# A change to a kernel

A Trainium2 kernel in raw Bass. Each change is traced through the code before it is run; then its result is given, and at the end why.

## The inputs

From the reference program:

~~~python
D_MODEL = 1024
BATCH = 1
SEQ = 1024
DEPTH = 1
GLA_HEADS = 4
GLA_DK = 64
GLA_DV = 128
GLA_RANK = 16
GLA_GATE_TEMP = 16.0
GLA_CHUNK = 64
GLA_WIDTH = GLA_HEADS * GLA_DV
DIFF_HEADS = 4
DIFF_DH = 64
DIFF_DV = 2 * DIFF_DH
DIFF_WIDTH = DIFF_HEADS * DIFF_DV
Q_BLOCK = 128
MIX_WIDTH = GLA_WIDTH + DIFF_WIDTH
REL_BUCKETS = 32
REL_MAX_DIST = 128
D_FF = 2816
CONV_WIDTH = 3
N_MOD = 6
EPS = 1e-6
IN_SIZES = (
    GLA_HEADS * GLA_DK,
    GLA_HEADS * GLA_DK,
    GLA_WIDTH,
    GLA_WIDTH,
    GLA_RANK,
    GLA_RANK,
    DIFF_HEADS * 2 * DIFF_DH,
    DIFF_HEADS * 2 * DIFF_DH,
    DIFF_WIDTH,
)
IN_TOTAL = sum(IN_SIZES)
_first_inputs = first_inputs
_narrow_inputs = first_inputs
DEPTH_2 = 2
GRID_W = 64
CTX_LEN = 256
MIX_WIDTH_2 = D_MODEL
S5_WIDTH = (3 * MIX_WIDTH_2) // 4
FNET_WIDTH = MIX_WIDTH_2 - S5_WIDTH
S5_H = 16
S5_GROUPS = S5_WIDTH // S5_H
S5_P = 64
FNET_GROUPS = 4
FNET_GW = FNET_WIDTH // FNET_GROUPS
POOL_WIDTH = MIX_WIDTH_2 // 2
CONV_K = 3
def setup_inputs(seed=0):
    out = dict(first_inputs(seed))
    for name, value in second_inputs(seed + 1).items():
        if name != "x":
            out[name + "_2"] = value
    return out
def setup_inputs(seed=0):
    import zlib
    import numpy as np
    out = dict(_drawn_inputs(seed))
    spreads = {}
    factors = {'diff_lambda_q1': 30.656,
     'diff_lambda_q2': 8.0,
     'ctx_2': 64.0,
     'c_ctx_2': 64.0,
     'norm_g_2': 8.0,
     'ada_b_2': 3.869,
     's5_lam_re_2': 64.0,
     's5_lam_im_2': 37.728,
     's5_log_step_2': 58.92,
     's5_b_re_2': 49.072,
     's5_b_im_2': 43.24,
     's5_c_re_2': 53.624,
     's5_c_im_2': 50.536,
     's5_d_2': 7.824,
     's5_glu_w_2': 2.905,
     's5_glu_b_2': 42.532,
     'pool_scale_2': 41.186,
     'final_g_2': 8.005}
    for name, (base, spread) in spreads.items():
        noise = np.random.default_rng([zlib.crc32(name.encode()), seed]).standard_normal(out[name].shape)
        drawn = base * np.exp(spread * noise) if base else spread * noise
        out[name] = __import__('jax').numpy.asarray(drawn.astype(out[name].dtype))
    for name, factor in factors.items():
        out[name] = (out[name] * factor).astype(out[name].dtype)
    return out
~~~

## The kernel

This version passes the check below. Parts that the changes do not touch are left out, as marked.

~~~python
import numpy as np
import concourse.bass as bass
from concourse import mybir
from contextlib import ExitStack
F32 = mybir.dt.float32
F32R = mybir.dt.float32r
ACT = mybir.ActivationFunctionType
ALU = mybir.AluOpType
P = 128
D = 1024
L = 1024
KD = D // P
# ... lines 13 to 17 left out
DK = 64
# ... lines 19 to 28 left out
K5 = S5W // P
# ... lines 30 to 63 left out
def in_pairs(engine, n, body, after_first=lambda: None):
# ... lines 65 to 68 left out
    if n >= 4:
        with engine.Fori(1, n // 2) as turn:
# ... lines 71 to 82 left out
class Streams:
    def __init__(self, nc, ctx):
        self.staged = [ctx.enter_context(nc.sbuf_tensor(f"w_staged{s}", [P, D], F32)) for s in range(2)]
        self.hi = [ctx.enter_context(nc.sbuf_tensor(f"w_hi{s}", [P, D], F32R)) for s in range(2)]
        self.lo = [ctx.enter_context(nc.sbuf_tensor(f"w_lo{s}", [P, D], F32R)) for s in range(2)]
        self.loaded = [ctx.enter_context(nc.semaphore(f"w_loaded{s}")) for s in range(2)]
        self.hi_ready = ctx.enter_context(nc.semaphore("w_hi_ready"))
        self.split = ctx.enter_context(nc.semaphore("w_split"))
        self.done = ctx.enter_context(nc.semaphore("strip_done"))
        self.evacuated = ctx.enter_context(nc.semaphore("strip_evacuated"))
        self.loads = [0, 0]
        self.ready = 0
        self.late = False
        self.strips = 0
        self.taken = 0
def project(nc, st, name, weights, n, kb, rhs_hi, rhs_lo, tokens, evacuator, evacuate, store=None, before=(), beside=None, stats=None,
            after=None, ahead=(), tail=None, late=False, early=0, vector_low=False, warm=0):
    base, loads, taken, ready = st.strips, tuple(st.loads), st.taken, st.ready
    pieces = [(a, min(BANK, tokens - a)) for a in range(0, tokens, BANK)]
    banks = len(pieces)
    second_late = st.late
    units = [weights[i] for i in range(n)] + list(ahead)
    widths = [w.shape[-1] for w in units]
# ... lines 106 to 111 stand in the diff
            def load(i):
                if i >= 2:
                    sp.wait_ge(st.split, base + i - 1)
                sp.dma_start(st.staged[i % 2][:, 0:widths[i]], units[i]).then_inc(st.loaded[i % 2], 16)
            def begin():
                if beside is not None:
                    beside.first(sp)
                for b in before:
                    b.sync(sp)
                    if b is lead:
                        for i in range(ready, ready + early):
                            load(i)
                if beside is not None:
                    beside.sync(sp)
            def put(i):
                if store.back is not None and i:
                    take_back(i - 1)
                sp.wait_ge(st.evacuated, taken + i + 1)
                sp.dma_start(store.to(i), store.places[i % 2][:, 0:tokens]).then_inc(store.stored[i % 2], 16)
            def take_back(i):
                sp.wait_ge(store.stored[i % 2], 16 * (i // 2) + 16)
                store.back(sp, i)
            if ready:
                begin()
            for i in range(ready + early, len(units)):
                load(i)
                if i == 1:
                    begin()
                if store is not None and 2 <= i < n:
                    put(i - 2)
            if store is not None:
# ... lines 143 to 149 stand in the diff
                engine.wait_ge(store.stored[i % 2], 16 * (i // 2))
            evacuate(i, i % 2, ps[i % 2][:, 0:tokens]).then_inc(st.evacuated, 1)
        @block.scalar
        def _(act):
# ... lines 154 to 164 left out
            def settle(i):
                if evacuator == "scalar":
                    take_out(act, i)
                if stats is not None:
# ... lines 169 to 172 left out
            for b in before:
                if b is lead and second_late:
# ... lines 175 to 177 left out
            for i in range(2, n):
                high(i)
                if beside is not None:
                    beside.scalar(act, i)
                settle(i - 2)
            for i in range(n, n + 2):
                if stats is not None and i == n + 1:
# ... lines 185 to 195 stand in the diff
                for b in before:
                    b.gpsimd(pool)
            if second_late:
                pool.wait_ge(st.split, base + 2)
            for i in () if vector_low else range(ready, len(units) - (late or stats is not None) if len(ahead) else n):
# ... lines 201 to 206 left out
                if beside is not None:
                    beside.gpsimd(pool, i)
        @block.vector
        def _(dve):
# ... lines 211 to 216 left out
            for b in before:
                if b is lead and second_late:
# ... lines 219 to 221 left out
                if b is lead and beside is not None:
# ... lines 223 to 233 left out
            for i in range(n):
                if stats is not None and i == n - 1:
                    last_strip()
                    if beside is not None:
                        beside.vector(dve, i)
                    break
# ... lines 240 to 243 left out
                if beside is not None:
                    beside.vector(dve, i)
                if after is not None:
                    dve.wait_ge(st.evacuated, taken + i + 1)
                    after(dve, i)
                if stats is not None:
                    stats.adds(dve, [i])
        @block.tensor
        def _(pe):
            def products(i, k, pieces=pieces):
                for part, (w, r) in enumerate(((st.hi, rhs_hi), (st.hi, rhs_lo), (st.lo, rhs_hi))):
# ... lines 255 to 262 stand in the diff
            pe.wait_ge(st.split, base + 1)
            for k in range(kb + LAG):
                if k < kb:
                    lead.reached(pe, k)
                    if k == 0 and lead.halved:
                        pe.wait_ge(lead.nm.half_split, lead.half0 + 1)
                        products(0, 0, pieces[:1])
                    pe.wait_ge(lead.nm.split, lead.split0 + k + 1)
                    products(0, k, pieces[1:] if k == 0 and lead.halved else pieces)
                if k == LAG:
                    pe.wait_ge(st.split, base + 2)
                if k >= LAG:
                    products(1, k - LAG)
# ... lines 276 to 281 stand in the diff
                stats.last_sums(pe)
    st.strips += n
    st.taken += n
    st.ready = len(ahead)
    st.late = late
    st.loads = [loads[0] + 16 * ((n + 1) // 2), loads[1] + 16 * (n // 2)]
def odd_mixer(nc, g, st, rhs_hi, rhs_lo, odd, proj, before, ahead):
    S = 4
# ... lines 290 to 295 left out
    base, loads, taken = st.strips, tuple(st.loads), st.taken
# ... lines 297 to 300 left out
    with ExitStack() as ctx:
# ... lines 302 to 352 left out
        def _(pe):
            def products(i, k):
                for part, (w, r) in enumerate(((st.hi, rhs_hi), (st.hi, rhs_lo), (st.lo, rhs_hi))):
                    for a in range(0, L, BANK):
                        last = nc.tensor.matmul(ps[i % 2][:, a:a + BANK], w[i % 2][:, k * P:(k + 1) * P], r[:, k, a:a + BANK],
                                                start=(k == 0 and part == 0), stop=(k == KD - 1 and part == 2))
                if k == KD - 1:
                    last.then_inc(st.done, 1)
# ... lines 361 to 372 left out
            for k in range(KD + LAG):
# ... lines 374 to 378 left out
                elif k < KD:
                    pe.wait_ge(before.nm.split, before.split0 + k + 1)
                    products(0, k)
                if k >= LAG:
                    products(1, k - LAG)
            for i in range(2, n):
# ... lines 385 to 389 left out
                for k in range(KD):
                    products(i, k)
# ... lines 392 to 446 left out
    st.ready = len(ahead)
    st.late = True
# ... lines 449 to 458 stand in the diff
        self.squared = ctx.enter_context(nc.semaphore("norm_squared"))
        self.added = ctx.enter_context(nc.semaphore("norm_added"))
        self.summed = ctx.enter_context(nc.semaphore("norm_summed"))
        self.rooted = ctx.enter_context(nc.semaphore("norm_rooted"))
        self.inverted = ctx.enter_context(nc.semaphore("norm_inverted"))
# ... lines 464 to 500 left out
class InverseRms(Part):
    def __init__(self, nc, g, nm, ctx, name, x, kb, tokens, rstd=None, psum=None, squares=None, acc=None, cols=None, halved=False):
        self.nc, self.g, self.nm, self.x, self.kb = nc, g, nm, x, kb
        self.tiles = tokens // P
        self.sq = squares
        if squares is None:
            self.sq = [ctx.enter_context(nc.sbuf_tensor(f"sq_{name}{s}", [P, tokens], F32))[:, :] for s in range(2)]
        self.acc = acc
        if acc is None:
            self.acc = ctx.enter_context(nc.sbuf_tensor(f"acc_{name}", [P, tokens], F32))[:, :]
        self.rstd, self.in_sbuf, self.placed0 = rstd, rstd is not None, nm.n_placed
        nm.n_placed += self.in_sbuf
        if cols is None:
            cols = ctx.enter_context(nc.sbuf_tensor(f"rms_cols_{name}", [P, whole_lines(tokens // P)], F32))[:, 0:tokens // P]
        self.cols = cols
        if psum is None:
            psum = ctx.enter_context(nc.psum_tensor(f"ps_{name}", [P, -(-tokens // BANK) * BANK], F32))
        self.ps = psum
        if rstd is None:
            self.rstd = psum[:, 0:tokens]
        self.strips0, self.added0, self.n0, self.half0, self.halved = nm.n_strips, nm.n_added, nm.n_norms, nm.n_half_out, halved
        self.warm = halved
        nm.n_strips += kb
        nm.n_added += kb - halved
# ... lines 525 to 533 left out
    def last_squares(self, act, out):
        k = self.kb - 1
# ... lines 536 to 543 left out
    def adds(self, dve, ks=None):
        nc, nm = self.nc, self.nm
        for k in range(self.kb) if ks is None else ks:
# ... lines 547 to 552 left out
    def mean(self, dve, ps=None):
        dve.wait_ge(self.nm.summed, self.n0 + 1)
        self.nc.vector.tensor_scalar(self.cols[:, :], (self.ps if ps is None else ps)[:, 0:self.tiles], 1.0 / (self.kb * P), EPS,
# ... lines 556 to 564 left out
    def last_sums(self, pe):
        k = self.kb - 1
# ... lines 567 to 575 left out
    def sums(self, pe):
        pe.wait_ge(self.nm.added, self.added0 + self.kb)
# ... lines 578 to 589 left out
    def scalar(self, act):
        self.squares(act, range(self.kb))
# ... lines 592 to 600 left out
class ScaleSplit(Part):
    def __init__(self, nc, g, nm, ctx, name, x, kb, weight, scale, shift, hi, lo, rstd, t, halved=False):
        self.nc, self.g, self.nm, self.x, self.kb, self.t, self.rstd = nc, g, nm, x, kb, t, rstd
        self.gain = ctx.enter_context(nc.sbuf_tensor(f"gain_{name}", [P, whole_lines(kb)], F32))[:, 0:kb]
        self.weight, self.scale, self.shift, self.hi, self.lo = weight, scale, shift, hi, lo
        self.split0, self.gain0, self.scaled0 = nm.n_split, nm.n_gains, nm.n_scaled
        self.half0, self.halved = nm.n_half_split, halved
        self.half_scaled0 = nm.n_half_scaled
        nm.n_half_scaled += halved
        nm.n_half_split += halved
        nm.n_split += kb
        nm.n_gains += 1
        nm.n_scaled += kb
# ... lines 614 to 616 left out
    def apply(self, dve):
        nc, nm, t = self.nc, self.nm, self.t
        for k in range(self.kb + 1):
# ... lines 620 to 628 left out
            if k < self.kb:
# ... lines 630 to 640 left out
    def scalar(self, act):
# ... lines 642 to 646 left out
        for k in range(self.halved, self.kb):
            act.wait_ge(self.nm.scaled, self.scaled0 + k + 1)
            self.nc.scalar.activation(self.hi[:, k, :], self.t[k % 2], ACT.Identity, bias=self.shift[:, k:k + 1]).then_inc(self.nm.hi_ready, 1)
class RunningRms(InverseRms):
    def __init__(self, nc, g, nm, ctx, name, x, kb, tokens, psum, squares, cols=None):
        super().__init__(nc, g, nm, ctx, name, x, kb, tokens, None, psum, squares, squares[0], cols)
        self.warm = True
        nm.n_strips, nm.n_added = self.strips0, self.added0
        self.squared = ctx.enter_context(nc.semaphore(f"squared_{name}"))
        self.counted = ctx.enter_context(nc.semaphore(f"counted_{name}"))
# ... lines 657 to 660 left out
    def count(self, pe, k):
        pe.wait_ge(self.squared, k + 1)
        for j in range(self.tiles):
            last = self.nc.tensor.matmul(self.ps[:, j:j + 1], self.sq[k % len(self.sq)][:, j * P:(j + 1) * P], self.g.ones[:, 0:1],
                                         start=(k == 0 and j == 0), stop=(k == self.kb - 1 and j == self.tiles - 1))
        last.then_inc(self.counted if k < self.kb - 1 else self.nm.summed, 1)
class NormaliseSplit(Part):
    def __init__(self, nc, g, nm, ctx, name, x, kb, weight, scale, shift, hi, lo, rms, t, summed=False, inverted=False, also=None):
        self.nm, self.rms, self.summed, self.inverted, self.also = nm, rms, summed, inverted, also
        self.split = ScaleSplit(nc, g, nm, ctx, name, x, kb, weight, scale, shift, hi, lo, rms.rstd, t, rms.halved)
        self.kb, self.split0, self.half0 = kb, self.split.split0, self.split.half0
# ... lines 672 to 681 left out
    def scalar(self, act):
        if not self.summed:
            self.rms.squares(act, range(self.kb))
# ... lines 685 to 687 left out
    def tensor(self, pe):
# ... lines 689 to 691 left out
        if self.also is not None:
            self.also.wait(pe, 0)
    def reached(self, pe, k):
        if self.also is not None and k == self.kb // 2:
            self.also.wait(pe, 1)
class SplitParts(Part):
    def __init__(self, nc, nm, x, kb, hi, lo, halved=False):
        self.nc, self.nm, self.x, self.kb, self.hi, self.lo = nc, nm, x, kb, hi, lo
        self.split0, self.half0, self.halved = nm.n_split, nm.n_half_split, halved
        nm.n_half_split += halved
        nm.n_split += kb
# ... lines 703 to 723 left out
class LoadStrips(Part):
    def __init__(self, x, dram, loaded, scalar_reads=False):
        self.x, self.dram, self.loaded, self.scalar_reads = x, dram, loaded, scalar_reads
# ... lines 727 to 764 left out
class S5Parameters:
# ... lines 766 to 770 left out
    def __init__(self, nc, g, f, ctx, par):
        def tile(name, cols, dt=F32):
            return ctx.enter_context(nc.sbuf_tensor(name, [P, cols], dt))[:, :]
        self.nc, self.g, self.f, self.par = nc, g, f, par
        self.lam, work = tile("s5_lam", 3 * GROUPS), tile("s5_work", 12 * GROUPS)
        self.pw = tile("s5_pw", 2 * (CT + 1) * GROUPS)
        self.pa, self.pb = tile("s5_pa", CT * GROUPS), tile("s5_pb", CT * GROUPS)
        self.b_in, self.wide_tmp = tile("s5_b", 2 * GROUPS * SH), tile("s5_tmp", GROUPS * SH)
        self.bits = tile("s5_bits", GROUPS, mybir.dt.int32)
        self.lam_loaded = ctx.enter_context(nc.semaphore("s5_lam_loaded"))
        self.loaded = ctx.enter_context(nc.semaphore("s5_par_in_loaded"))
        self.by_dve = ctx.enter_context(nc.semaphore("s5_by_dve"))
        self.by_act = ctx.enter_context(nc.semaphore("s5_by_act"))
        self.by_pool = ctx.enter_context(nc.semaphore("s5_par_by_pool"))
        self.raised = ctx.enter_context(nc.semaphore("s5_raised"))
        self.factored = ctx.enter_context(nc.semaphore("s5_factored"))
        self.out = par_views(par)
        part = lambda t, i: t[:, i * GROUPS:(i + 1) * GROUPS]
        self.lam_re, self.lam_im, self.step = (part(self.lam, i) for i in range(3))
        (self.ar, self.ai, self.turns, self.sin, self.sin_h, self.mag, self.cos, self.f_re, self.f_im, self.den, self.t0,
         self.t1) = (part(work, i) for i in range(12))
        self.powers = self.pw.rearrange("p (k c g) -> p k c g", c=2, g=GROUPS)
        self.count = 0
# ... lines 794 to 797 left out
    def sync(self, sp):
        for to, name in ((self.b_in, "s5_b"), (self.par[:, 2 * GROUPS * SH:4 * GROUPS * SH], "s5_c")):
            sp.dma_start(to, self.g.dram[name]).then_inc(self.loaded, 16)
# ... lines 801 to 920 left out
    def place_inputs(self, pool, half):
# ... lines 922 to 928 left out
        to, x, y, op = (("bb_re", b_re, b_im, ALU.subtract), ("bb_im", b_im, b_re, ALU.add))[half]
        at = 3 + 3 * half
        pool.wait_ge(by_pool, at)
        v.tensor_tensor(out[to], x, wide(self.f_re), ALU.mult).then_inc(by_pool, 1)
        v.tensor_tensor(tmp, y, wide(self.f_im), ALU.mult).then_inc(by_pool, 1)
        pool.wait_ge(by_pool, at + 2)
        v.tensor_tensor(out[to], out[to], tmp, op).then_inc(by_pool, 1)
def front(nc, g, st, nm, lam, x_in, mixed, cond):
    PIECES = 4
    HALF = KD // 2 * BANK
    with ExitStack() as ctx:
# ... lines 940 to 950 left out
        row = [ctx.enter_context(nc.sbuf_tensor(f"ada_row{s}", [P, BANK], F32)) for s in range(PIECES)]
# ... lines 952 to 976 left out
        def _(act):
# ... lines 978 to 998 left out
            act.wait_ge(line.stored, 16)
# ... lines 1000 to 1006 left out
        def _(pe):
            pe.wait_ge(silu_ready, 1)
            def piece(i):
# ... lines 1010 to 1046 left out
def projections(nc, g, st, x_in, qk, fwd, mixed, kst_tok, decay, norm, hi, lo, cond, image_stored):
# ... lines 1048 to 1059 left out
    base, loads = st.strips, tuple(st.loads)
# ... lines 1061 to 1068 left out
    with ExitStack() as ctx:
# ... lines 1070 to 1083 left out
        stored = g.early("v_stored")
# ... lines 1085 to 1101 left out
        def _(sp):
            def piece(p):
# ... lines 1104 to 1173 left out
        def _(pe):
            def products(i, k):
                for part, (u, r) in enumerate(((st.hi, hi), (st.hi, lo), (st.lo, hi))):
                    for a in range(0, L, BANK):
                        last = nc.tensor.matmul(ps[i % 2][:, a:a + BANK], u[i % 2][:, k * P:(k + 1) * P], r[:, k, a:a + BANK],
                                                start=(k == 0 and part == 0), stop=(k == KD - 1 and part == 2))
                if k == KD - 1:
                    last.then_inc(st.done, 1)
# ... lines 1182 to 1206 left out
            def turn_tiles(j):
# ... lines 1208 to 1210 left out
                else:
                    pe.wait_ge(stored, j)
# ... lines 1213 to 1240 left out
        def _(dve):
# ... lines 1242 to 1305 left out
            for i in range(n):
                if i < N_IN:
                    place_strip(i)
                elif i > N_IN:
                    j = i - 1 - N_IN
                    dve.wait_ge(turned, j + 1)
                    nc.vector.tensor_copy(vtok[:, :, j, :], ps_v[:, :, :]).then_inc(stored, 1)
# ... lines 1313 to 1323 left out
            nc.vector.tensor_copy(vtok[:, :, 2 * HEADS - 1, :], ps_v[:, :, :]).then_inc(stored, 1)
    st.strips += n
    st.ready = 0
    st.loads = [loads[0] + 16 * ((n + 1) // 2), loads[1] + 16 * (n // 2)]
def gla_mixer(nc, g, mixed, kd, vtok, qk, fwd, kst_tok, decay, states):
# ... lines 1329 to 1332 left out
    with ExitStack() as ctx:
# ... lines 1334 to 1347 left out
        done = g.early("gla_done")
# ... lines 1349 to 1368 left out
        def _(sp):
            def back(to, at, n, loaded):
                sp.dma_start(to, g.dram["spill"][at:at + n].rearrange("n p t -> p n t")).then_inc(loaded, 16)
# ... lines 1372 to 1532 left out
class BiasLine:
    def __init__(self, nc, g, ctx, onehot, line):
        self.nc, self.g, self.onehot, self.line = nc, g, onehot, line
        self.table = ctx.enter_context(nc.sbuf_tensor("rel_table", [BUCKETS, HEADS], F32))
        self.loaded = g.early("bias_loaded")
        self.looked_up = g.early("bias_looked_up")
        self.copied = g.early("bias_copied")
        self.stored = g.early("bias_line_stored")
    def load(self, act):
        act.dma_start(self.table[:, :], self.g.dram["rel_table"]).then_inc(self.loaded, 16)
        act.dma_start(self.onehot, self.g.dram["onehot"]).then_inc(self.loaded, 16)
# ... lines 1544 to 1552 left out
    def store(self, act):
        act.wait_ge(self.copied, LINE // BANK)
        act.dma_start(self.g.dram["line"], self.line).then_inc(self.stored, 16)
def bias_image(g, engine, image_stored, piece):
    t, h = piece // HEADS, piece % HEADS
    rows = bass.AP(tensor=g.dram["line"].tensor, offset=h * LINE + L - P - t * P, ap=[[LINE, 1], [1, P], [1, L]])
    engine.dma_start(g.dram["bias"][h:h + 1, t * P:(t + 1) * P, :], rows).then_inc(image_stored, 16)
def diff_lambda(nc, g, lam, ctx):
# ... lines 1561 to 1566 left out
    def load(act):
        act.dma_start(rows[:, :, :].rearrange("p a d -> p (a d)"), g.dram["lambda"].to_broadcast([P, 4 * DK])).then_inc(loaded, 16)
# ... lines 1569 to 1583 left out
class Positions(Part):
    def __init__(self, nc, g, ctx, room):
        self.nc, self.g = nc, g
        self.row, self.part, self.step = room[:, 0, :].bitcast(mybir.dt.int32), room[:, 1, :].bitcast(mybir.dt.int32), room[:, 2:4, :]
        self.loaded = g.early("pos_loaded")
        self.by_dve = g.early("pos_by_dve")
# ... lines 1590 to 1610 left out
def general_bias(nc, g, image_stored):
# ... lines 1612 to 1614 left out
    with ExitStack() as ctx:
# ... lines 1616 to 1626 left out
        stored = g.early("general_stored")
        block = ctx.enter_context(nc.Block())
        @block.sync
        def _(sp):
            uneven = sp.value_load(g.uneven[0:1, 0:1], min_val=0, max_val=1)
            with sp.If(uneven > 0):
# ... lines 1633 to 1637 left out
                for t in range(TT):
                    sp.wait_ge(by_dve, (t + 1) * C)
                    sp.dma_start(g.dram["bias"][:, t * P:(t + 1) * P, :].rearrange("h p k -> p h k"), bias[:, :, :]).then_inc(stored, 16)
                sp.wait_ge(stored, 16 * TT)
        @block.vector
        def _(dve):
            v = nc.vector
            uneven = dve.value_load(g.uneven[0:1, 0:1], min_val=0, max_val=1)
            with dve.If(uneven > 0):
# ... lines 1647 to 1661 left out
                for t in range(TT):
                    at = t * C
                    if t:
                        dve.wait_ge(by_dve, at)
                        dve.wait_ge(stored, 16 * t)
# ... lines 1667 to 1680 left out
def diff_attention(nc, g, st, mixed, kd, vtok, lam, image_stored):
    N = HEADS * TT
    base, loads = st.strips, tuple(st.loads)
    with ExitStack() as ctx:
# ... lines 1685 to 1717 left out
        def score_bank(n, i, piece):
            return piece + (2 + n % 2 if i else 0)
# ... lines 1720 to 1745 left out
        def _(pe):
            def scores(n):
                h = n // TT
                pe.wait_ge(q_ready, n + 1)
                for half in range(2):
                    if n:
                        pe.wait_ge(biased, 2 * n - 1 + half)
                    for i in range(2):
                        row, piece = slice(DK * i, DK * i + DK), half ^ (i * n % 2)
                        at = piece * BANK
                        last = nc.tensor.matmul(ps_s[:, score_bank(n, i, piece), :], qs[n % 2][row, :], kd[row, h, at:at + BANK],
# ... lines 1757 to 1869 left out
    st.ready = 2
class ChunksBack:
    def __init__(self, nc, g, ctx, u, norm, spilled, most, last):
        self.nc, self.g, self.u, self.norm, self.spilled, self.most, self.last = nc, g, u, norm, spilled, most, last
    def load(self, sp, i):
        if i == 0:
            sp.wait_ge(self.spilled, 16)
            sp.wait_ge(self.norm.nm.scaled, self.norm.split.scaled0 + KD)
        n = P // SH
# ... lines 1879 to 1884 stand in the diff
        pe.wait_ge(self.last, 16 * CT)
class StepMatrices:
    N = GROUPS // MB
    OPS = 12
    def __init__(self, nc, g, ctx, room, par):
        def tile(name, shape):
            return ctx.enter_context(nc.sbuf_tensor(name, shape, F32))
        self.nc, self.g = nc, g
        self.of = par_views(par)
        self.bp = tile("s5_bp", [P, 2, MB, CT, SH])
        self.cp = room[:, 0:2 * MB * SLOTS * SH].rearrange("p (c i e h) -> p c i e h", c=2, i=MB, h=SH)
        self.bt, self.taps = tile("s5_bt", [P, 2, MB, P]), tile("s5_taps", [SH, MB, 2 * CT - 1, SH])
        self.skip, self.tmp = tile("s5_skip", [SH, GROUPS, SH]), tile("s5_mat_tmp", [P, MB * SLOTS * SH])
        self.skipped = ctx.enter_context(nc.semaphore("s5_skipped"))
        self.by_pool = ctx.enter_context(nc.semaphore("s5_by_pool"))
        self.turned = ctx.enter_context(nc.semaphore("s5_turned"))
        self.tapped = ctx.enter_context(nc.semaphore("s5_tapped"))
        self.bt_out = ctx.enter_context(nc.semaphore("s5_bt_out"))
        self.taken = ctx.enter_context(nc.semaphore("s5_taken"))
        self.cp_stored = ctx.enter_context(nc.semaphore("s5_cp_stored"))
        self.bt_stored = ctx.enter_context(nc.semaphore("s5_bt_stored"))
        self.taps_stored = ctx.enter_context(nc.semaphore("s5_taps_stored"))
# ... lines 1907 to 1993 left out
class SecondAda:
# ... lines 1995 to 1999 left out
    def __init__(self, nc, g, ctx, cond, w):
        self.nc, self.g, self.cond = nc, g, cond
        self.w = w
        self.acc = [ctx.enter_context(nc.sbuf_tensor(f"ada2_acc{s}", [P, 2, BANK], F32)) for s in range(2)]
        self.loaded = [ctx.enter_context(nc.semaphore(f"ada2_loaded{s}")) for s in range(2)]
        self.weighted = ctx.enter_context(nc.semaphore("ada2_weighted"))
        self.summed = ctx.enter_context(nc.semaphore("ada2_summed"))
        self.modulated = ctx.enter_context(nc.semaphore("ada2_modulated"))
# ... lines 2008 to 2013 left out
    def load(self, sp, q):
        if q >= 2:
            sp.wait_ge(self.weighted, self.ops(q - 1))
        sp.dma_start(self.w[q % 2], self.g.dram["w_ada"][self.FIRST + q // 4, :, (q % 4) * self.WIDE:(q % 4 + 1) * self.WIDE]
                     ).then_inc(self.loaded[q % 2], 16)
# ... lines 2019 to 2051 left out
def gated_ffn(nc, g, st, x, hi, lo, ps_dn, before, t_gate, t_val, a_hi, a_lo, mats, ada, ahead, ps_up, context, into):
    base, loads = st.strips, tuple(st.loads)
# ... lines 2054 to 2065 left out
    def pieces(j):
        ready = lambda j: ada.finished(min(3 * (j - 1) + 1, ada.QUARTERS) - 1) if j >= 1 else 0
        return range(ready(j - 1), ready(j))
    with ExitStack() as ctx:
# ... lines 2070 to 2083 left out
        def _(sp):
            ada.load(sp, 0)
            ada.load(sp, 1)
            for i in range(2, n + 2):
                sp.wait_ge(st.split, base + i - 1)
                sp.dma_start(st.staged[i % 2][:, :], units[i]).then_inc(st.loaded[i % 2], 16)
                if 6 <= i < ada.QUARTERS + 4:
                    ada.load(sp, i - 4)
# ... lines 2092 to 2099 left out
                if i == gate_unit(context.SUMS - 1):
                    sp.wait_ge(ada.weighted, ada.ops(ada.QUARTERS))
                    context.load(sp)
# ... lines 2103 to 2122 left out
        def _(pe):
# ... lines 2124 to 2179 left out
            for j in range(1, KF):
# ... lines 2181 to 2184 left out
                if len(pieces(j - 1)):
                    pe.wait_ge(ada.modulated, ada.mods(pieces(j - 1)[-1] + 1))
# ... lines 2187 to 2322 left out
    st.ready = len(ahead)
    st.loads = [loads[0] + 16 * (n // 2), loads[1] + 16 * (n // 2)]
class IntoBlockTwo:
    BY_POOL = KD // 2
    def __init__(self, nc, g, ctx, x, first, second, sq, spilled):
        self.nc, self.g, self.x, self.first, self.second, self.sq, self.spilled = nc, g, x, first, second, sq, spilled
        self.scaled = ctx.enter_context(nc.semaphore("x2_scaled"))
        self.by_pool = ctx.enter_context(nc.semaphore("x2_coded_by_pool"))
        self.by_dve = ctx.enter_context(nc.semaphore("x2_coded_by_dve"))
        self.row = sq[0][0:1, :]
        self.in_row = ctx.enter_context(nc.semaphore("x2_in_row"))
        self.row_by_act = ctx.enter_context(nc.semaphore("x2_row_by_act"))
        self.row_by_dve = ctx.enter_context(nc.semaphore("x2_row_by_dve"))
        self.squared = ctx.enter_context(nc.semaphore("x2_squared"))
    def add_code(self, engine, k):
# ... lines 2338 to 2341 left out
        return engine.tensor_tensor(grid, grid, code, ALU.add)
    def coded(self, engine, k):
        if k < self.BY_POOL:
            engine.wait_ge(self.by_pool, k + 1)
        else:
            engine.wait_ge(self.by_dve, k - self.BY_POOL + 1)
# ... lines 2348 to 2390 left out
class ContextNorm:
    SUMS, APPLY = KF - 3, KF - 2
    def __init__(self, nc, g, ctx, xc, room, weight, scale, shift):
        self.nc, self.g, self.xc, self.weight, self.scale, self.shift = nc, g, xc, weight, scale, shift
        self.sq = [r.rearrange("p c n -> p (c n)").rearrange("p (k t) -> p k t", t=LC) for r in room]
        self.cols = ctx.enter_context(nc.sbuf_tensor("context_cols", [P, LC // P], F32))
        self.gain = ctx.enter_context(nc.sbuf_tensor("context_gain", [P, KD], F32))
        self.loaded = ctx.enter_context(nc.semaphore("context_loaded"))
        self.squared = ctx.enter_context(nc.semaphore("context_squared"))
        self.added = ctx.enter_context(nc.semaphore("context_added"))
        self.summed = ctx.enter_context(nc.semaphore("context_summed"))
        self.inverted = ctx.enter_context(nc.semaphore("context_inverted"))
        self.rooted = ctx.enter_context(nc.semaphore("context_rooted"))
        self.spread = ctx.enter_context(nc.semaphore("context_spread"))
        self.scaled = ctx.enter_context(nc.semaphore("context_scaled"))
    def load(self, sp):
        sp.dma_start(self.xc, self.g.dram["ctx"].rearrange("(k p) t -> p k t", p=P)).then_inc(self.loaded, 16)
# ... lines 2408 to 2448 left out
class SplitContext(Part):
    def __init__(self, nc, ctx, xc, hi, lo):
        self.nc, self.xc, self.hi, self.lo = nc, xc, hi, lo
        self.high = ctx.enter_context(nc.semaphore("context_high"))
        self.low = ctx.enter_context(nc.semaphore("context_low"))
# ... lines 2454 to 2467 left out
def load_bt(nc, g, engine, b, room, loaded):
    return engine.dma_start(room, g.dram["bt"].rearrange("b k p n -> (b k) p n")[bass.ds(b, 1), :, :]
                            .rearrange("a p (r n) -> p (a r) n", n=LC)).then_inc(loaded, 16)
def scan_and_outputs(nc, g, f, st, u, hist, hi, lo, over_hi, over_lo, back, bt_loaded):
    N, UP = GROUPS // GB, GROUPS // MB
    S = 2
    n = S + KD
    base, loads, taken = st.strips, tuple(st.loads), st.taken
# ... lines 2476 to 2492 left out
    yf = [free_hi[:, r, :] for r in (2, 6)]
# ... lines 2494 to 2515 left out
    with ExitStack() as ctx:
# ... lines 2517 to 2523 left out
        updated = ctx.enter_context(nc.semaphore("s5_updated"))
# ... lines 2525 to 2533 left out
        folded = ctx.enter_context(nc.semaphore("fnet_folded"))
        y_stored = ctx.enter_context(nc.semaphore("fnet_stored"))
        loaded = [ctx.enter_context(nc.semaphore(f"s5_out_loaded{s}")) for s in range(ROOMS)]
        gathered = [ctx.enter_context(nc.semaphore(f"s5_gathered_{d}")) for d in ("fwd", "bwd")]
        done = ctx.enter_context(nc.semaphore("s5_out_done"))
        gelued = ctx.enter_context(nc.semaphore("s5_gelued"))
        stored = [ctx.enter_context(nc.semaphore(f"s5_out_stored{s}")) for s in range(2)]
# ... lines 2541 to 2545 left out
        block = ctx.enter_context(nc.Block())
        @block.sync
# ... lines 2548 to 2554 stand in the diff
            def put(j, s):
                sp.wait_ge(st.evacuated, taken + j + (S + 1))
# ... lines 2557 to 2576 left out
            def load(b):
                s = b % ROOMS
                sp.dma_start(cp_room[s], g.dram["cp"][b].rearrange("p c i n -> p (c i n)").rearrange("p (r t) -> p r t", t=cp_room[s].shape[-1])
                             ).then_inc(loaded[s], 16)
                sp.dma_start(tap_room[s], g.dram["toeplitz"][b].rearrange("p i n -> p (i n)").rearrange("p (r t) -> p r t", t=tap_room[s].shape[-1])
                             ).then_inc(loaded[s], 16)
            load(0)
            load(1)
            for s in range(2):
                sp.wait_ge(z_stored[s], 16 * (KD // 2))
# ... lines 2587 to 2598 stand in the diff
        @block.gpsimd
        def _(pool):
            pool.wait_ge(st.done, base + n)
# ... lines 2602 to 2609 left out
        def _(pe):
# ... lines 2611 to 2620 left out
            back.wait_most(pe)
            for b in range(UP):
                q, k = b % slots, b % 2
                if (b + 1) * MB > (K5 - 1) * (P // SH) >= b * MB:
                    back.wait_last(pe)
# ... lines 2626 to 2702 left out
        def _(act):
# ... lines 2704 to 2706 left out
                nc.scalar.copy(st.hi[s][:, 0:width], st.staged[s][:, 0:width]).then_inc(st.hi_ready, 1)
            def forward(b, k, turn, first):
                act.wait_ge(updated, b + 1)
                for c in range(2):
                    last = nc.scalar.copy(place(lower, 1, NC5, c, b), half(lower, c, k))
                last.then_inc(low_placed, 1)
            in_pairs(act, UP, forward)
            for i in range(S):
                high(i + S, i, 0)
                nc.scalar.copy(u_f[:, i * PER:(i + 1) * PER, :], ps_b[:, i, :].rearrange("p (a t) -> p a t", t=LC)).then_inc(st.evacuated, 1)
            def gate(j, s, turn, first):
                act.wait_ge(st.done, j + (base + S + 1))
# ... lines 2719 to 2736 left out
            def gelu(b, s, turn, first):
                act.wait_ge(done, b + 1)
                if not first:
                    act.wait_ge(stored[s], turn * 16)
                nc.scalar.activation(y[s].rearrange("p i c -> p (i c)"), ps_b[:, s, 0:GB * NLAT], ACT.Gelu_apprx_tanh).then_inc(gelued, 1)
            def put(b, s):
                act.wait_ge(gelued, b + 1)
                act.dma_start(g.dram["y"][:, bass.ds(b * GB, GB), :], y[s]).then_inc(stored[s], 16)
# ... lines 2745 to 2751 left out
            act.wait_ge(stepped, SCANNED)
            in_pairs(act, N, batch)
            gelu(N - 1, (N - 1) % 2, (N - 1) // 2, False)
            put(N - 1, (N - 1) % 2)
        @block.vector
        def _(dve):
            nc.vector.memset(hist[:, 0, :, :], 0.0).then_inc(stepped, 1)
            def backward(b, k, turn, first):
                dve.wait_ge(updated, b + 1)
                for c in range(2):
                    from_ps = half(upper, c, k)
# ... lines 2763 to 2797 left out
            def fold(i):
                even, odd = ps_y[:, i, 1:HALF], odd_part[:, i, :]
                nc.vector.tensor_tensor(yf[i][:, 1:HALF], even, odd, ALU.add).then_inc(folded, 1)
                nc.vector.tensor_tensor(yf[i][:, HALF + 1:L][:, ::-1], even, odd, ALU.subtract).then_inc(folded, 1)
                nc.vector.tensor_copy(yf[i][:, 0:HALF + 1:HALF], ps_y[:, i, 0:L:L - 1]).then_inc(folded, 1)
# ... lines 2803 to 2810 left out
    st.ready = 2
    st.taken += n
    st.loads = [loads[0] + 16 * (n // 2), loads[1] + 16 * (n // 2)]
class LoadGelu(Part):
    def __init__(self, nc, g, nm, ctx, ya, hi, lo):
        self.nc, self.g, self.nm, self.ya, self.hi, self.lo = nc, g, nm, ya, hi, lo
        self.loaded = [ctx.enter_context(nc.semaphore(f"ya_loaded{k}")) for k in range(K5)]
        self.split0, self.half0, self.halved = nm.n_split, nm.n_half_split, True
        nm.n_half_split += 1
        nm.n_split += K5
# ... lines 2821 to 2824 left out
    def sync(self, sp):
        chunks = self.g.dram["y"].rearrange("p g c -> (p g c)").rearrange("(t k p c) -> k p t c", t=CT, p=P, c=NLAT)
        for k in range(K5):
            sp.dma_start(self.ya[:, k, :].rearrange("p (t c) -> p t c", t=CT), chunks[k]).then_inc(self.loaded[k], 16)
    def scalar(self, act):
        for k in range(K5):
# ... lines 2831 to 2837 left out
    def vector(self, dve):
# ... lines 2839 to 2842 left out
        for k in range(1, K5):
            dve.wait_ge(self.nm.hi_ready, self.split0 + k + 1)
            self.low(k, slice(0, NLAT)).then_inc(self.nm.split, 1)
def store_output(nc, g, x, rms):
    with ExitStack() as ctx:
        scaled = ctx.enter_context(nc.semaphore("out_scaled"))
        stored = ctx.enter_context(nc.semaphore("out_stored"))
# ... lines 2850 to 2865 left out
        def _(sp):
            for k in range(KD):
                sp.wait_ge(scaled, k + 1)
                sp.dma_start(g.dram["out"][k * P:(k + 1) * P, :], x[:, k, :]).then_inc(stored, 16)
            sp.wait_ge(stored, 16 * KD)
class Tiles:
    pass
def build(nc, dram, stop=None):
    g, f = Tiles(), Tiles()
    g.dram = dram
    whole = ExitStack()
    with whole:
        def tile(ctx, name, shape, dt=F32, side="left"):
            return ctx.enter_context(nc.sbuf_tensor(name, shape, dt, side=side))
        def semaphore(name):
            return whole.enter_context(nc.semaphore(name))
# ... lines 2882 to 2891 left out
        x_spilled, z_loaded, yf_loaded = semaphore("x_spilled"), semaphore("z_loaded"), semaphore("yf_loaded")
        u_most, u_last = semaphore("s5_u_loaded"), semaphore("s5_u_last_loaded")
# ... lines 2894 to 2921 left out
        st = Streams(nc, whole)
        st.g = g
# ... lines 2924 to 2992 left out
        with ExitStack() as ctx:
            parts = ctx.enter_context(ExitStack())
            hi, lo = tile(parts, "e_hi", [P, KD, LS], F32R), tile(parts, "e_lo", [P, KD, LS], F32R)
            with ExitStack() as inner:
                def chunked(i, s, ps):
                    return nc.vector.tensor_copy(to_u.places[s][:, :].rearrange("p (j c) -> p j c", j=CT),
# ... lines 2999 to 3002 left out
                back = ChunksBack(nc, g, inner, u, latents, x_spilled, u_most, u_last)
                rooms = bt_rooms(lo[:, :, 0:LC].bitcast(F32), hi[:, :, 0:LC].bitcast(F32))
                def first_matrices(act):
# ... lines 3006 to 3012 stand in the diff
            hist = tile(scanning, "s5_hist", [P, NC5 + 1, 2, GROUPS], side="right")
            parts.close()
            over_hi, over_lo = tile(ctx, "over_hi", [P, KD, LS]), tile(ctx, "over_lo", [P, KD, LS])
            scan_and_outputs(nc, g, f, st, u, hist, hi, lo, over_hi, over_lo, back, bt_loaded)
# ... lines 3017 to 3020 left out
        with ExitStack() as ctx:
            ya, sig = tile(ctx, "ya", [P, K5, L]), tile(ctx, "glu", [P, K5, L])
            yf = tile(ctx, "y_fnet", [P, KD - K5, L])
            loads = (LoadStrips(x[:, :, :], g.dram["z"].rearrange("k p t -> (k p) t"), z_loaded),
                     LoadStrips(yf[:, :, :], g.dram["yf"].rearrange("k p t -> (k p) t"), yf_loaded))
            hi, lo = tile(ctx, "ya_hi", [P, K5, L], F32R), tile(ctx, "ya_lo", [P, K5, L], F32R)
# ... lines 3027 to 3036 left out
            class GateInputs:
# ... lines 3038 to 3047 left out
                def vector(self, dve, i):
                    if i < 0:
                        return
                    if i == 0:
                        for part in loads:
                            part.vector(dve)
                        for q in range(K5, KD):
                            nc.vector.tensor_tensor(y[:, q, :], x[:, q, :], yf[:, q - K5, :], ALU.mult)
# ... lines 3056 to 3058 left out
            project(nc, st, "glu", g.dram["w_glu"], K5, K5, hi, lo, L, "scalar", gate, before=(gelu, SigmoidTable()), beside=GateInputs(), after=mix,
# ... lines 3060 to 3173 left out
SCRATCH = {"line": (HEADS, LINE), "bias": (HEADS, L, L), "bt": (GROUPS // GB, GB // MB, P, 2 * MB * P), "cp": (GROUPS // GB, P, 2, GB, P),
           "taps": (SH, GROUPS, (2 * CT - 1) * SH), "u": (S5W, CT, NC5), "y": (P, GROUPS, NLAT), "z": (KD, P, L),
           "yf": (KD - K5, P, L), "x2": (D, L)}
def program(nc, arrays, stop=None):
    dram = {n: nc.dram_tensor(f"in_{n}", v.shape, mybir.dt.int32 if v.dtype == np.int32 else F32, kind="ExternalInput").ap() for n, v in arrays.items()}
# ... lines 3179 to 3189 left out
~~~

## The check

Each version is built for the chip and then run in the instruction-level simulator with its race detector on. The run must end, and the outputs must be finite and agree with the reference within bounds. A version can fail by a data race, a semaphore race, a deadlock, NaN or inf, wrong values, a read of memory that it has not written, or a refusal by the build. The simulator fills memory that was never written with NaN and refuses most reads of bytes that still belong to an earlier tile. The race detector takes semaphore waits and drains, with what follows from them, as order. Queue order serves between TensorE's matmuls and transposes, except in the row-tile case below; on another engine it does not order a compute instruction's write after an earlier compute instruction's read, whatever the distance. It also counts as data races, when nothing orders them, two engines on one PSUM bank and 32-partition quadrant, reads included; two matmuls from different row tiles of one tiling mode into one bank and quadrant; and two Pool instructions in which different Q7 cores both read or both write the same 16 partitions, the cores being counted from each operand's start partition. A wait on an engine's compute instruction covers its earlier compute instructions. Most reads of SBUF or PSUM bytes last written under another tensor's name are refused, padding included.

## Change 1, to the kernel above

~~~diff
--- before.py
+++ after.py
@@ -106,6 +106,8 @@
     lead = [b for b in before if b.split0 is not None][0]
     with ExitStack() as ctx:
         ps = [ctx.enter_context(nc.psum_tensor(f"ps_{name}{s}", [P, banks * BANK], F32)) for s in range(2)]
+        if tail is not None:
+            first_piece = ctx.enter_context(nc.semaphore(f"first_piece_{name}"))
         block = ctx.enter_context(nc.Block())
         @block.sync
         def _(sp):
@@ -143,7 +145,8 @@
                 put(n - 2)
                 put(n - 1)
                 for s in range(2):
-                    sp.wait_ge(store.stored[s], 16 * ((n + 1 - s) // 2))
+                    if not (store.left_open and s == (n - 1) % 2):
+                        sp.wait_ge(store.stored[s], 16 * ((n + 1 - s) // 2))
         def take_out(engine, i):
             engine.wait_ge(st.done, base + i + 1)
             if store is not None and i >= 2:
@@ -185,11 +188,11 @@
                     settle_last()
                     break
                 settle(i - 2)
+                if tail is not None and i == n + 1:
+                    act.wait_ge(first_piece, 1)
+                    tail(act)
                 if i < len(units) - late:
                     high(i)
-            if tail is not None:
-                act.wait_ge(st.done, base + n)
-                tail(act)
         @block.gpsimd
         def _(pool):
             if ready:
@@ -255,8 +258,9 @@
                     for a, m in pieces:
                         last = nc.tensor.matmul(ps[i % 2][:, a:a + m], w[i % 2][:, k * P:(k + 1) * P], r[:, k, a:a + m],
                                                 start=(k == 0 and part == 0), stop=(k == kb - 1 and part == 2))
-                if k == kb - 1:
+                if k == kb - 1 and pieces[-1][0] + pieces[-1][1] == tokens and (len(pieces) > 1 or tail is None):
                     last.then_inc(st.done, 1)
+                return last
             for b in before:
                 b.tensor(pe)
             keep_warm(nc, st.g, ps[0][:, 0:2 * P], warm)
@@ -276,6 +280,14 @@
             for i in range(2, n):
                 pe.wait_ge(st.split, base + i + 1)
                 pe.wait_ge(st.evacuated, taken + i - 1)
+                if tail is not None and i == n - 1:
+                    for piece in pieces:
+                        for k in range(kb):
+                            last = products(i, k, [piece])
+                        if piece is pieces[0]:
+                            last.then_inc(first_piece, 1)
+                    last.then_inc(st.done, 1)
+                    break
                 for k in range(kb):
                     products(i, k)
             if stats is not None:
@@ -449,10 +461,10 @@
     st.taken += FIRST_Z
     st.loads = [loads[0] + 16 * (n // 2), loads[1] + 16 * (n // 2)]
 class Store:
-    def __init__(self, nc, ctx, name, tokens, to, back=None):
+    def __init__(self, nc, ctx, name, tokens, to, back=None, left_open=None):
         self.places = [ctx.enter_context(nc.sbuf_tensor(f"{name}_place{s}", [P, tokens], F32)) for s in range(2)]
-        self.stored = [ctx.enter_context(nc.semaphore(f"{name}_stored{s}")) for s in range(2)]
-        self.to, self.back = to, back
+        self.stored = [(left_open or ctx).enter_context(nc.semaphore(f"{name}_stored{s}")) for s in range(2)]
+        self.to, self.back, self.left_open = to, back, left_open is not None
 class Norms:
     def __init__(self, nc, ctx):
         self.gained = ctx.enter_context(nc.semaphore("norm_gained"))
@@ -1879,6 +1891,9 @@
         rows = self.g.dram["u"][i * P:(i + 1) * P, :, :]
         for j in range(CT):
             sp.dma_start(self.u[j * SH:(j + 1) * SH, i * n:(i + 1) * n, :], rows[:, j, :].rearrange("(g h) c -> h g c", h=SH)).then_inc(self.most if i < K5 - 1 else self.last, 16)
+    def load_last(self, sp):
+        sp.wait_ge(self.stored, 16 * (K5 // 2))
+        self.load(sp, K5 - 1)
     def wait_most(self, pe):
         pe.wait_ge(self.most, 16 * CT * (K5 - 1))
     def wait_last(self, pe):
@@ -2548,7 +2563,7 @@
         def _(sp):
             def weights(i, s):
                 sp.dma_start(st.staged[s][:, :], g.dram["w_fz"][i]).then_inc(st.loaded[s], 16)
-            back.load(sp, K5 - 1)
+            back.load_last(sp)
             for b in range(slots, UP):
                 sp.wait_ge(updated, b - (slots - 1))
                 load_bt(nc, g, sp, b, room[b % slots], bt_loaded[b % slots])
@@ -2587,12 +2602,11 @@
             sp.wait_ge(by_pe, FNET_IN)
             load(2)
             for b in range(ROOMS, N):
-                if b == 5:
-                    for i in range(S):
-                        sp.wait_ge(folded, 3 * (i + 1))
-                        sp.dma_start(g.dram["yf"][i], yf[i]).then_inc(y_stored, 16)
                 sp.wait_ge(done, b - ROOMS + 1)
                 load(b)
+            for i in range(S):
+                sp.wait_ge(folded, 3 * (i + 1))
+                sp.dma_start(g.dram["yf"][i], yf[i]).then_inc(y_stored, 16)
             for s in range(2):
                 sp.wait_ge(stored[s], 16 * (N // 2))
             sp.wait_ge(y_stored, 16 * S)
@@ -3006,7 +3020,8 @@
                     for b, room in enumerate(rooms):
                         load_bt(nc, g, act, b, room, bt_loaded[b])
                 to_u = Store(nc, inner, "u", LS, lambda i: g.dram["u"][bass.ds(i * P, P), :, :].rearrange("p j c -> p (j c)"),
-                             back.load)
+                             back.load, left_open=ctx)
+                back.stored = to_u.stored[(K5 - 1) % 2]
                 project(nc, st, "u", g.dram["w_u"], K5, KD, hi, lo, LS, "vector", chunked, to_u,
                         before=(context, latents), ahead=[g.dram["w_fz"][i] for i in range(2)], tail=first_matrices, warm=7)
             entering.close()
~~~

### Trace

1. The hunks in order.
 - `project`: a semaphore `first_piece_{name}` is made when `tail` is given.
 - The closing store waits skip slot `(n - 1) % 2` when `store.left_open`.
 - On the scalar queue, `tail(act)` moves before the last `high`, behind `first_piece`.
 - `products` gets a narrower `done` condition and returns `last`.
 - The last strip runs piece by piece when a tail exists.
 - `Store`: the `stored` semaphores go on the `left_open` stack. The places stay on `ctx`.
 - `ChunksBack.load_last` waits on `stored`, then loads chunk 5.
 - The scan's sync queue calls `load_last`.
 - The `yf` stores move from `b == 5` to after the loop.
 - The caller passes `left_open=ctx` and sets `back.stored`.

2. Constants: K5 = 768/128 = 6 and KD = 8. `u[j * SH:...]` fills 128 partitions with SH = 16, so CT = 8. The row splits into CT × NC5. With 1024 tokens plus 256 of context, LS would be 1280 and NC5 160. The defining lines are left out, but `SCRATCH["u"]` and `lo[:, :, 0:LC]` fit this. The pieces are then (0,512), (512,512) and (1024,256), in three banks.

3. Does `done` keep its count? In strips 0 to 4, `products(i, k)` uses all pieces, so the last ends at 1280 = tokens and `len(pieces) > 1`: one increment at k = 7. For strip 5 each call passes one piece and `tail` is not None, so nothing is added inside, and `last.then_inc(st.done, 1)` adds one. The total is 6, as before. Projections without a tail end their full list at tokens, including the `pieces[1:]` case, so they still increment. No instruction gets two increments, since `pieces[0]` is not the final piece.

4. Is accumulation sound in the new order? Each piece has its own bank. Its start falls on k = 0, part 0, and its stop on k = 7, part 2. No group clears another group's bits. The PE waited for `st.evacuated` at taken + 4 before touching ps[1], so strip 3 has left.

5. Can the early tail overwrite live operands? The rooms come from `lo[:, :, 0:LC]` and `hi[:, :, 0:LC]`, columns 0 to 255. `first_piece` fires on the last matmul of columns 0 to 511. The Trainium skill's TensorE page says matmuls complete in program order, so every earlier strip's read is covered. What remains reads columns 512 and up, disjoint from the rooms.

6. Can the scalar queue deadlock? It waits for `first_piece` at i = 7. Strip 5 needs split base + 6, and the high half for it was made at i = 5, earlier on this queue. `high(7)` replaces slot 1, which strip 5 reads, and only follows. The staged load for unit 7 waits on split, not on the tail. No cycle appears. The body of `high` is left out and unchanged.

7. Semaphore values of the store: slot 1 carries strips 1, 3 and 5, so 48 at the end. `load_last` waits for `16 * (K5 // 2)` = 48, and `(K5 - 1) % 2` = 1 is the right slot. `take_back(3)` wanted 32 and ran before put(5) was issued, so no foreign increment meets that wait. Slot 0 still closes with 16 * (7 // 2) = 48. The DRAM read of chunk 5 is therefore behind its write, and the semaphore lives on the outer stack.

8. What about the source of that DMA? put(5) reads `store.places[1][:, 0:1280]`, 5120 bytes per partition. `places` is still entered on `ctx`, which the caller passes as `inner`. The old wait ensured the read was over before `inner` closed. Now only the scan's sync queue waits for it. The places' bytes are free for `hist`, `over_hi`, `over_lo` and the scan's own tensors while the DMA may still read. Leaving a block is not shown to wait for a DMA, and the DMA page makes the full semaphore count the evidence that data landed.

9. Which new writer can meet those bytes? `hist` is [P, NC5+1, 2, GROUPS] F32: 161 × 2 × 48 × 4 = 61,824 bytes, on the right side. Known on the left: Streams 6 × 4096 = 24,576, hi and lo 2 × 40,960 = 81,920, and x, 32,768 (u seems to lie in x's bytes, given the `spilled` wait). That is 139,264. With about 212,992 usable, a `hist` at the far right starts at 151,168 or lower. Place 0 and place 1 take 10,240 more above hi and lo. Place 1 ends at 149,504 plus every global tensor and every `inner` tensor allocated before the Store. It clears `hist` only if those come to at most 1,664 bytes. The latents' norm, with its gain and work tiles, is made before `to_u`, and masks, ones and modulation tiles also exist. Overlap is likely, though the allocation lines are left out.

10. Is the writer ordered by another path? DVE does `memset(hist[:, 0, :, :], 0.0)` with no wait. ACT's `forward(0, ...)` waits for `updated` 1 and writes places 1 to NC5 of hist. `updated` for b = 0 rests on `back.wait_most(pe)`, which counts chunks 0 to 4. Chunk 4's load followed slot 0's 48; chunk 3's followed slot 1's 32. Neither implies slot 1's 48. `back.wait_last(pe)` comes only for the batch crossing group 40. So the early hist writes, from b = 0 on, have no order with the DMA read of place 1.

11. The moved `yf` stores: all ROOMS rooms are loaded before the old point at b = 5 too, since the loop starts at ROOMS. Reusing a room at b ≥ 5 adds no new bytes, unless a left-out writer reuses rows 2 and 6. `folded` reaches 6 without help from anything that this queue issues after the room loads, and the closing `y_stored` wait remains. This closes on the printed lines.

12. Weighing: compute order, counts and the tail's columns hold. The weak point is the source buffer of put(5), freed with `inner` while only its semaphore outlives it. The size estimate puts it under `hist`, written by engines that waited only for `most`. The forecast is an unordered SBUF write against a DMA read; a pass is possible only if the unseen layout keeps place 1 clear.

Verdict before the run: it fails with a data race (chance of passing: 36 in 100).

### Result

The version failed with a data race.

~~~text
RaceCondition: Single-core race (core 0)
WRITE(s5_hist) without proper synchronization with prior op READ(u_place1) that updates u_stored1 to 48, but this WRITE only waited on u_stored1 >= 32 since its last clear or decrement (8 increments before that are not counted). The prior op is SDMA packets on HWDGE queue of SP (qSPDynamicHW) engines 0,1,2,3,4,5,6,7,8,9,10,11,12,13,14,15 (#477 on engine 0).
Prior Instruction I-13419 :  SP DMACopy wait:S[strip_evacuated]>=14 out=[dt.float32@scratch_u_set+819200:[[1280, 128], [1, 1280]]] in=[dt.float32@u_place1_set:[[1280, 128], [1, 1280]]] queue=qSPDynamicHW mode=Copy oob_is_err=True cce_op=AluOpType.bypass single_packet=False ant_dge_precooked=True  update:S[u_stored1]+=16
Current Instruction I-15060 : DVE TensorCopy wait:S[s5_updated]>=1 out=[dt.float32@s5_hist_set+989280:[[15456, 64], [1, 3], [96, 32]]] in=[dt.float32@ps_updates_set+131103:[[2048, 64], [160, 3], [-1, 32]]] 
~~~

## Trying a fix

Steps 8 to 10 found it. The prior read of `u_place1`, which raises `u_stored1` to 48, is `put(5)`. The DVE TensorCopy into `s5_hist` is `backward`, behind `s5_updated` 1 and only `u_stored1` 32. ACT's `forward` has the same gap, so both queues need 48.

~~~diff
--- before.py
+++ after.py
@@ -1892,6 +1892,8 @@
         for j in range(CT):
             sp.dma_start(self.u[j * SH:(j + 1) * SH, i * n:(i + 1) * n, :], rows[:, j, :].rearrange("(g h) c -> h g c", h=SH)).then_inc(self.most if i < K5 - 1 else self.last, 16)
+    def wait_stored(self, engine):
+        engine.wait_ge(self.stored, 16 * (K5 // 2))
     def load_last(self, sp):
-        sp.wait_ge(self.stored, 16 * (K5 // 2))
+        self.wait_stored(sp)
         self.load(sp, K5 - 1)
     def wait_most(self, pe):
@@ -2725,4 +2727,5 @@
                     last = nc.scalar.copy(place(lower, 1, NC5, c, b), half(lower, c, k))
                 last.then_inc(low_placed, 1)
+            back.wait_stored(act)
             in_pairs(act, UP, forward)
             for i in range(S):
@@ -2770,4 +2773,5 @@
         @block.vector
         def _(dve):
+            back.wait_stored(dve)
             nc.vector.memset(hist[:, 0, :, :], 0.0).then_inc(stepped, 1)
             def backward(b, k, turn, first):
~~~

Strips 1, 3 and 5 raise slot 1's semaphore to exactly 48, and its stores were all issued before the scan's block, so neither new wait can deadlock. DVE and ACT then write `hist` only after the last place has been read, and no space is added. The sync queue already waits for 48. The remaining risk is a scan writer in a left-out line on Pool, or a hidden fault around the moved `yf` stores. A pass is likely. Chance of passing: 85 in 100.

The patched version passed the check.

The run confirms that count 48 on DVE and ACT closes the race; the patched version was not run on a chip. The patch cures the fault and keeps the change's open store. It gives up the overlap between that store and the first `hist` writes; PE gets no new wait. No run tested either wait alone, and the message shows no overlap for the row that the memset writes. No other printed place needs mending.

## Why change 1 failed

The rule comes from the DMA page of the Trainium skill: only the full semaphore count means that all of a DMA's data has landed, so a compute engine may overwrite a source buffer only once it knows that the DMA is over, here by that count. Before the change, the unconditional `sp.wait_ge(store.stored[s], 16 * ((n + 1 - s) // 2))` protected the place until its bytes were reused. The printed lines give the first `hist` writes no other order against that read, so on a chip a late read could store `hist` values into scratch `u` (not run).

The trace in hindsight. Step 8 decided it, by separating the outliving semaphore from the freed place, and step 10 holds with its count of 32 on slot 1. The result settles step 2's inferred 1280 and 160: the row of `hist` is 15456 = 161 × 96 elements. It also settles step 9's doubt. That step's 139,264 and margin of 1,664 bytes recount correctly, but it left the overlap at "likely", since it rested on left-out allocations and a guess about u. Step 10 quoted the ACT path and the DVE memset; the reported write is the DVE's copy for the upper partitions, inside its "from b = 0 on". Nothing in the result contradicts step 11, and the patched version passed with the moved `yf` stores in place.

To carry over. When a DMA's completion wait is moved past the close of its source buffer's scope, check every engine that first writes the reused bytes for a path to the full count, beyond the queue that needs the DMA's result.
